# A change to a kernel

A Trainium2 kernel in Tile. Each change is traced through the code before it is run; then its result is given, and at the end why.

## The inputs

From the reference program:

~~~python
D_MODEL = 1024
BATCH = 1
SEQ = 512
DEPTH = 1
HEAD_DIM = 64
MOBA_HEADS = 8
NSA_HEADS = 8
NSA_GROUPS = 2
NSA_HPG = NSA_HEADS // NSA_GROUPS
N_HEADS_TOTAL = MOBA_HEADS + NSA_HEADS
MOBA_WIDTH = MOBA_HEADS * HEAD_DIM
NSA_WIDTH = NSA_HEADS * HEAD_DIM
NSA_KV_WIDTH = NSA_GROUPS * HEAD_DIM
MOBA_BLOCK = 256
MOBA_TOPK = 3
CMP_LEN = 32
CMP_STRIDE = 16
CMP_HIDDEN = 256
SEL_BLOCK = 64
SEL_TOPN = 16
WINDOW = 512
NUM_BUCKETS = 32
MAX_DISTANCE = 1024
Q_CHUNK = 64
EPS = 1e-6
NEG = -1e30
BIG = 1e30
SPLIT_SIZES = (MOBA_WIDTH, MOBA_WIDTH, MOBA_WIDTH, MOBA_WIDTH, NSA_WIDTH, NSA_KV_WIDTH, NSA_KV_WIDTH, NSA_KV_WIDTH, NSA_KV_WIDTH, NSA_KV_WIDTH, NSA_KV_WIDTH, 3 * NSA_HEADS, NSA_WIDTH, 2 * D_MODEL)
IN_WIDTH = sum(SPLIT_SIZES)
kernel_name = 'hybrid_moba_nsa_gated_block'
_drawn_inputs = setup_inputs
def setup_inputs(seed: int = 0) -> dict:
    key = jax.random.key(seed)
    ks = jax.random.split(key, 19)
    def normal(k, shape, s):
        return jax.random.normal(k, shape, jnp.float32) * s
    def gain(k, shape):
        return 1.0 + 0.1 * jax.random.normal(k, shape, jnp.float32)
    L = DEPTH
    flat = CMP_LEN * HEAD_DIM
    return {
        'x': normal(ks[0], (BATCH, SEQ, D_MODEL), 1.0),
        'norm_w': gain(ks[1], (L, D_MODEL)),
        'w_in': normal(ks[2], (L, D_MODEL, IN_WIDTH), D_MODEL ** -0.5),
        'q_norm_a': gain(ks[3], (L, HEAD_DIM)),
        'k_norm_a': gain(ks[4], (L, HEAD_DIM)),
        'q_norm_b': gain(ks[5], (L, HEAD_DIM)),
        'k_norm_cmp': gain(ks[6], (L, HEAD_DIM)),
        'k_norm_sel': gain(ks[7], (L, HEAD_DIM)),
        'k_norm_win': gain(ks[8], (L, HEAD_DIM)),
        'cmp_pos_k': normal(ks[9], (L, CMP_LEN, HEAD_DIM), 0.1),
        'cmp_w1_k': normal(ks[10], (L, flat, CMP_HIDDEN), flat ** -0.5),
        'cmp_w2_k': normal(ks[11], (L, CMP_HIDDEN, HEAD_DIM), CMP_HIDDEN ** -0.5),
        'cmp_pos_v': normal(ks[12], (L, CMP_LEN, HEAD_DIM), 0.1),
        'cmp_w1_v': normal(ks[13], (L, flat, CMP_HIDDEN), flat ** -0.5),
        'cmp_w2_v': normal(ks[14], (L, CMP_HIDDEN, HEAD_DIM), CMP_HIDDEN ** -0.5),
        'rel_bias': normal(ks[15], (NUM_BUCKETS, N_HEADS_TOTAL), 0.5),
        'w_branch_a': normal(ks[16], (L, MOBA_WIDTH, D_MODEL), MOBA_WIDTH ** -0.5),
        'w_branch_b': normal(ks[17], (L, NSA_WIDTH, D_MODEL), NSA_WIDTH ** -0.5),
        'w_out': normal(ks[18], (L, D_MODEL, D_MODEL), D_MODEL ** -0.5),
    }
def setup_inputs(seed=0):
    import zlib
    import numpy as np
    out = dict(_drawn_inputs(seed))
    spreads = {}
    factors = {'norm_w': 3.103,
     'q_norm_a': 8.0,
     'k_norm_a': 8.0,
     'q_norm_b': 8.0,
     'k_norm_cmp': 8.0,
     'k_norm_sel': 8.0,
     'k_norm_win': 8.0,
     'cmp_pos_k': 8.0,
     'cmp_pos_v': 7.002}
    for name, (base, spread) in spreads.items():
        noise = np.random.default_rng([zlib.crc32(name.encode()), seed]).standard_normal(out[name].shape)
        drawn = base * np.exp(spread * noise) if base else spread * noise
        out[name] = jnp.asarray(drawn.astype(out[name].dtype))
    for name, factor in factors.items():
        out[name] = (out[name] * factor).astype(out[name].dtype)
    return out
~~~

## The kernel

This version passes the check below. Parts that the changes do not touch are left out, as marked.

~~~python
import heapq
import itertools
from collections import deque
from contextlib import ExitStack
import numpy as np
import concourse.bass as bass
import concourse.tile as tile
from concourse import mybir
from concourse._compat import with_exitstack
F32 = mybir.dt.float32
F32R = mybir.dt.float32r
AF = mybir.ActivationFunctionType
ALU = mybir.AluOpType
AX = mybir.AxisListType
S = 512
D = 1024
DH = 64
P = 128
NT = S // P
KT = D // P
NEG = -1e30
EPS = 1e-6
TW = 640
NG = 16
C32 = 32
CMPH = 256
COFF, NCST = {}, 0
for _n, _w in (("ident", P), ("ii", DH), ("cmask", NT * C32), ("rowv", NT), ("hmask", 2), ("pos", 32), ("w2", 256)):
# ... lines 29 to 37 stand in the diff
DX = 6.5e3
DSUM = 6.5e3
NRAW = 6
SCRATCH = 2048
NWARM = 44
LAT = 60
SHARE_A = 1.0
SHARE_F = 1.1
SHARE_C = 1.0
# ... lines 47 to 50 left out
QA, KA_, VA, ZA, QB, KC, VC, KSL, VSL, KWN, VWN, GB, ZB, GM = (
# ... lines 52 to 65 left out
def tok_layout():
    lay, n = {}, 0
    for name, cols in tok_pieces().items():
        kk = WT // len(cols)
# ... lines 70 to 73 left out
def hybrid_kernel(ctx: ExitStack, tc: tile.TileContext, x, x0, xT, wtok, wchan, wgate, gains, w1,
                  relone, wbr, wout, consts, out):
    nc = tc.nc
    cp = ctx.enter_context(tc.tile_pool(name="cp", bufs=1))
    wp = ctx.enter_context(tc.tile_pool(name="wp", bufs=NW))
    pg = ctx.enter_context(tc.tile_pool(name="pg", bufs=2, space=bass.MemoryType.PSUM))
    pss = ctx.enter_context(tc.tile_pool(name="pss", bufs=2, space=bass.MemoryType.PSUM))
    pst = ctx.enter_context(tc.tile_pool(name="pst", bufs=3, space=bass.MemoryType.PSUM))
    pso = ctx.enter_context(tc.tile_pool(name="pso", bufs=1, space=bass.MemoryType.PSUM))
    drp = ctx.enter_context(tc.tile_pool(name="drp", bufs=1, space=bass.MemoryType.DRAM))
# ... lines 84 to 86 left out
    def nm(s):
        uid[0] += 1
        return f"{s}{uid[0]}"
    now = [0.0]
    heap, seq = [], itertools.count()
    free = {"A": 1900.0, "D": 0.0, "P": 800.0, "Q": 400.0}
    OUT = {"A": 105, "D": 85, "P": 30}
    done, marked = {}, {}
    ap_ = ctx.enter_context(tc.tile_pool(name="att", bufs=NATT))
    sp = ctx.enter_context(tc.tile_pool(name="sp", bufs=2))
    RES = {"g": (pg, 2), "s": (pss, 2), "t": (pst, 3), "o": (pso, 1), "sb": (sp, 3), "gmt": (sp, 3), "nraw": (sp, 2),
           "ph": (sp, 3), "P": (sp, 2), "p0": (sp, 2), "T": (sp, 2), "pf": (sp, 2)}
    held = {k: [] for k in RES}
# ... lines 100 to 107 left out
    def cd(n):
        return 65 + 1.045 * n
# ... lines 110 to 113 left out
    def either(n):
        return {"d": cd(n), "P": cg(n)}
    def ends(k, t, n):
        t = max(t, free[k.upper()])
        if k in lock:
            o = lock["d" if k == "P" else "P"]
            return max(t + n, o + n - 55 if o > t else 0.0)
        return (max(t, lock["d"]) if k == "p" else t) + n
    class Chain:
        def __init__(c, t=None, held=False):
            c.t = now[0] if t is None else t
            c.q = deque()
            c.held = held
        def start(c, t):
            c.t, c.held = t, False
            if c.q:
                c.push()
        def push(c):
            heapq.heappush(heap, (c.t, next(seq), c))
        def do(c, cost, fn, frees=None, slot=None):
            c.q.append((cost, fn, frees, slot))
            if len(c.q) == 1 and not c.held:
                c.push()
            return c
        def mark(c, *names):
            def f():
                for n in names:
                    done[n] = c.t
                    for fn in marked.pop(n, ()):
# ... lines 143 to 145 left out
        def after_mark(name, fn):
            if name in done:
                fn()
            else:
                marked.setdefault(name, []).append(fn)
        def call(c, fn):
            return c.do(None, fn)
        def step(c):
            cost, fn, frees, slot = c.q[0]
            if slot:
                t = room(slot)()
                if t is None:
                    waiters[slot].append(c)
                    return
                if t > c.t:
                    c.t = t
                    c.push()
                    return
            if cost is None:
                fn()
            else:
                end, k = min((ends(k, c.t, n), k) for k, n in cost.items())
                if k in lock:
                    lock[k] = end
                free[k.upper()] = end
                c.t = end + OUT[k.upper()] + LAT
                fn(ENG[k])
            if frees is not None:
                release(frees() if callable(frees) else frees, c.t)
            c.q.popleft()
            if c.q:
                c.push()
        def ready(c):
            return None if c.q or c.held else c.t
    def dma(dst, src, n, t=None):
        nc.sync.dma_start(out=dst, in_=src)
        free["Q"] = max(free["Q"], (now[0] if t is None else t) + 1000) + max(450, n * P / 360)
        return free["Q"] + 1000
    def run_until(t):
        now[0] = max(now[0], t)
        while heap and heap[0][0] <= now[0]:
            heapq.heappop(heap)[2].step()
    def alloc(tag, name, shape=(P, 512), dt=F32):
        pool, n = RES[tag]
        t = pool.tile(list(shape), dt, name=nm(name), tag=tag, bufs=n)
        keep.append(t)
        h = held[tag]
        if len(h) >= n:
            h.remove(min((z for z in h if z[0] is not None), key=lambda z: z[0]))
        owner[id(t)] = o = [None, tag]
        h.append(o)
        return t
    def psum(tag, name, dt=F32):
        return alloc(tag, name, dt=dt)
    def release(t, when=None):
        o = owner[id(t)]
        o[0] = now[0] if when is None else when
        for c in waiters[o[1]]:
            c.t = max(c.t, o[0])
            c.push()
        waiters[o[1]].clear()
    def room(*tags):
        def f():
            r = 0.0
            for tag in tags:
                if len(held[tag]) >= RES[tag][1]:
                    t = [z[0] for z in held[tag] if z[0] is not None]
# ... lines 213 to 217 left out
    def need(*names):
        def f():
            t = [done.get(n) for n in names]
            return None if None in t else max(t)
        return f
    def all_of(*chains):
        def f():
            t = [c.ready() for c in chains]
            return None if None in t else max(t)
        return f
    class Stream:
        def __init__(w, raws, bufs, hi, lo):
            w.raws, w.bufs, w.mk_hi, w.mk_lo = raws, bufs, hi, lo
            w.raw, w.out, w.chain, w.i, w.loaded, w.freed = {}, {}, {}, 0, 0, 0
        def load(w, force=False):
            i = w.loaded
            if i < len(w.raws) and i - w.freed < (NRAW if force else w.bufs):
                src, n = w.raws[i]
                t = wp.tile([P, WT], F32, name=nm("wr"), tag="wraw", bufs=NRAW)[:, :n]
                w.raw[i] = t, dma(t, src, 4 * n)
                w.loaded += 1
        def used(w):
            w.freed += 1
            while w.loaded < len(w.raws) and w.loaded - w.freed < w.bufs:
                w.load()
        def split(w, upto):
            while len(w.chain) < min(upto, len(w.raws)):
                i = len(w.chain)
                if w.loaded <= i:
                    assert w.loaded - w.freed < NRAW
                    w.load(True)
                raw, t = w.raw[i]
                n = w.raws[i][1]
                hi, lo = w.mk_hi(i)[:, :n], w.mk_lo(i)[:, :n]
                w.out[i] = hi, lo
                c = w.chain[i] = Chain(max(now[0], t))
                def f(e, hi=hi, raw=raw):
                    if e is nc.scalar:
                        e.copy(hi, raw)
                    else:
                        e.tensor_scalar(hi, raw, 1.0, 1.0, op0=ALU.mult, op1=ALU.mult)
                c.do({"A": ca(n), "P": 78 + n}, f).mark((w, 0, i))
                c.do(either(n), lambda e, hi=hi, lo=lo, raw=raw: e.tensor_sub(lo, raw, hi.bitcast(F32))).mark((w, 1, i))
                c.call(w.used)
        def take(w, n, width):
            w.split(w.i + n)
            r = []
            for i in range(w.i, w.i + n):
                hi, lo = w.out.pop(i)
                r += [(hi[:, k:k + width], lo[:, k:k + width], w.chain[i])
                      for k in range(0, hi.shape[-1], width)]
            w.i += n
            return r
    def mm3(dst, sts, mvs, rows=1, start=True, stop=True, again=False):
        n = len(sts)
        cost = cm(dst.shape[-1]) * rows
        for k in range(0, n, rows):
            ks = range(k, k + rows)
            cs = {id(z[2]): z[2] for i in ks for z in (sts[i], mvs[i]) if z[2]}.values()
            if cs:
                yield all_of(*cs)
            for a, b in ((0, 0), (1, 0), (0, 1)):
                for i in ks:
# ... lines 281 to 284 left out
    hh = cp.tile([P, KT, S], F32R, name="hh")
    hl = cp.tile([P, KT, S], F32R, name="hl")
# ... lines 287 to 316 left out
        c.do({"D": 70}, lambda e: e.tensor_scalar(v(ss), v(ss), 1.0 / n, EPS, op0=ALU.mult, op1=ALU.add))
        c.do({"p": 430 + 150 * w}, lambda e: e.tensor_tensor(v(dst), v(ss), mhalf[:parts, :w], op=ALU.pow))
    def att(name, dt=F32R):
        return ap_.tile([P, 512], dt, name=nm(name), tag="a")
# ... lines 321 to 326 left out
    now[0] = 700.0
    xat[0] = dma(first[:, :S + KT], x0, 2080)
    pw = pg.tile([P, 512], F32, name="pw", tag="g")
    for _ in range(NWARM):
# ... lines 331 to 341 left out
    def x_square(k):
# ... lines 343 to 346 left out
        def add():
# ... lines 348 to 359 left out
    def x_rms():
        yield need("sq")
        yield room("o")
        ps = psum("o", "pss")
# ... lines 364 to 367 left out
        c.do({"D": 70}, lambda e: e.tensor_scalar(rx, ps[:, :NT], 1.0 / D, EPS, op0=ALU.mult, op1=ALU.add), ps)
        c.do({"p": 1030}, lambda e: e.tensor_tensor(rx, rx, mhalf[:, :NT], op=ALU.pow))
        c.mark("rx").call(lambda: [fn() for fn in rx_todo])
# ... lines 371 to 373 left out
    def x_diag(c):
        c.call(lambda: setattr(c, "t", max(c.t, done["ident"])))
        c.do({"p": 160}, lambda e: e.tensor_scalar(nrx, rx, -1.0, 1.0, op0=ALU.mult, op1=ALU.mult))
        rh, rl = (cp.tile([P, NT], dt_, name=n_) for n_, dt_ in (("rxh", F32R), ("rxl", F32)))
        c.do({"p": 160}, lambda e: e.tensor_scalar(rh, rx, 1.0, 1.0, op0=ALU.mult, op1=ALU.mult))
        c.do({"D": 70}, lambda e: e.tensor_sub(rl, rx, rh.bitcast(F32)))
        for r in (rh.bitcast(F32), rl):
            d = att("dg")
            dg.append(d)
            c.do(either(512), lambda e, r=r, d=d: e.tensor_mul(
# ... lines 384 to 387 left out
    def x_rows():
        yield need("dg")
        yield room("t")
        ps = psum("t", "prx")
        for i in range(2):
            nc.tensor.matmul(ps, onesr, dg[i], start=(i == 0), stop=(i == 1))
        yield cm(S) * 2
        Chain(now[0] + 230).do({"A": 478}, lambda e: e.copy(R, ps), ps).mark("R")
    tlay, _ = tok_layout()
    cnames = list(chan_pieces())
    def tok_tiles(name):
        i0, nt, n, kk = tlay[name]
        return [(wtok[i0 + i][:, :kk * n], kk * n) for i in range(nt)]
    def chan_tiles(name):
        return [(wchan[cnames.index(name), i], 512) for i in range(2)]
    ORDER_T = ("v", "qk0", "kc", "qk1", "vc", "kb", "qb", "vb", "za0", "za1", "za2", "za3", "zb0", "zb1", "zb2", "zb3")
# ... lines 404 to 410 stand in the diff
    def operand(p_, w, j):
        s_ = wsum[w]
        return {1: lambda: quads(w)[0, j], 2: lambda: quads(w)[1, j], 4: lambda: quads(w)[3, j], 5: lambda: s_[0, j], 6: lambda: s_[1, j],
                3: lambda: s_[2, j], 7: lambda: s_[3, j]}[p_]()
    def sum_weights():
        flat = lambda z: z.rearrange("j p n -> (j p n)").rearrange("(r n) -> r n", n=2048)
        jobs = []
        for i in range(3):
            (a11, a12, a21, a22), (s1, s2, s4, s3) = ([flat(z[k]) for k in range(4)] for z in (quads(i), wsum[i]))
            jobs.append((((s1, a21), (s3, a21), (s2, a11), (s4, a12)), ((s1, a22), (s3, a11), (s2, s1), (s4, s2))))
        def copy(t, z):
            Chain(t).call(lambda: nc.scalar.dma_start(out=z[0], in_=z[1], max_dma_last_dim=2048))
        def add(t, z):
            for r in range(2):
                Chain(t + DSUM * r).call(lambda r=r: nc.gpsimd.dma_start(
                    out=z[0][r * 64:r * 64 + 64], in_=z[1][r * 64:r * 64 + 64], accum_op=ALU.add, max_dma_last_dim=2048))
        for i in range(3):
# ... lines 428 to 435 stand in the diff
            tiles += [(operand(p_, 0, j), 512) for p_ in (1, 2)] + last4 + [(operand(p_, 0, j), 512) for p_ in (5, 6, 3, 7)]
            last4 = [(operand(4, 0, j), 512)]
    tiles += last4
    for j in range(4):
        for p_ in (1, 2, 5, 6, 3, 7):
            tiles.append((operand(p_, 1, j), 512))
        tiles += [(wbr[j, 1], 512), (operand(4, 1, j), 512), (wbr[j + 4, 1], 512)]
    for p_, c in [(p_, c) for p_ in (1, 2) for c in range(2)] + [(p_, c) for c in range(2) for p_ in (5, 6, 3, 7, 4)]:
        tiles += [(operand(p_, 2, 2 * c + i), 512) for i in range(2)]
    from_att = set()
    for n_ in ORDER_T:
        if n_ in tlay and tlay[n_][1] == KT:
            o_ = sum(len(tok_tiles(z)) if z in tlay else 2 for z in ORDER_T[:ORDER_T.index(n_)])
            from_att |= set(range(o_, o_ + KT, 2))
    W = Stream(tiles, NRAW - 1, lambda i: att("wh") if i in from_att else wp.tile([P, WT], F32R, name=nm("wh"), tag="whi"),
               lambda i: att("wl") if i in from_att else wp.tile([P, WT], F32R, name=nm("wl"), tag="wlo"))
    W1 = Stream([(w1[kv, q], 512) for kv in range(2) for q in range(8)], 1, lambda i: att("vh"), lambda i: att("vl"))
    def ahead(f):
        W.split(W.i + min(4, int(f * 4 + 0.8)))
    def gemm_tok(name, emit, tags="gggg"):
        _, nt, n, kk = tlay[name]
        ws = []
        for t in range(NT):
            yield room(tags[t])
            ps = psum(tags[t], "pgt")
            for k in range(KT):
# ... lines 462 to 464 left out
                h = hh[:, k, t * P:(t + 1) * P], hl[:, k, t * P:(t + 1) * P], None
# ... lines 466 to 471 left out
    def more(n, used):
        i = W.i
        while i < W.i + n:
            used += i not in from_att
            if used > NW:
# ... lines 477 to 479 left out
    def gemm_first(name, emit, tags="ggss"):
        n = tlay[name][2]
        ps = [psum(tag, "pgf") for tag in tags]
        for k in range(KT):
            w = W.take(1, n)[0]
            W.split(W.i + 2) if k < 5 else more(k, 4)
            for a, b in ((0, 0), (1, 0), (0, 1)):
                yield need(f"xl{k}" if a else f"xh{k}")
                if b or not a:
                    yield need((W, b, k))
                for t in range(NT):
                    nc.tensor.matmul(ps[t][:, :n], (hl if a else hh)[:, k, t * P:(t + 1) * P], w[b],
# ... lines 492 to 500 left out
        ps = psum("g", "pgc")
# ... lines 502 to 513 left out
    def split(ch, dst, src, frees=None):
# ... lines 515 to 538 left out
    def proj_norm(name, gi, tags="gggg"):
        toks[name] = [None] * NT
        def emit(t, ps):
            toks[name][t] = att(name, F32)
            ch = Chain(now[0] + 230)
            if name == "kb":
                e_ = sp.tile([P, 24], F32, name=nm("ge"), tag="ge", bufs=4)
                ch.do({"A": 164}, lambda e: e.activation(e_, ps[:, 256:280], AF.Exp, scale=nrx[:, t:t + 1]))
            norm(ch, toks[name][t], ps, t, 4 if name == "kb" else 8, gi)
            if name == "kb":
                def g1(e):
# ... lines 550 to 563 left out
                ch.do({"D": 396}, lambda e, dst=dst, src=src, r=r: e.scalar_tensor_tensor(
                    dst[:, :, 1, :], src, r, dst[:, :, 0, :].bitcast(F32), op0=ALU.mult, op1=ALU.subtract),
                    ps if i == len(outs) - 1 else None)
# ... lines 567 to 577 left out
        ps = psum("t", "pR")
# ... lines 579 to 582 left out
        c.do({"D": 598}, lambda e: e.tensor_copy(rt[:, :S], ps), ps)
# ... lines 584 to 588 left out
    def load_bias(h):
        T = alloc("T", "T")
# ... lines 591 to 648 left out
        ch = Chain(now[0] + 230)
        ch.do({"A": 160}, lambda e: e.activation(t1, u, AF.Square))
        ch.do({"D": 200}, lambda e: e.tensor_scalar(t1, t1, 0.044715, 1.0, op0=ALU.mult, op1=ALU.add))
        ch.do({"D": 200}, lambda e: e.tensor_mul(t1, t1, u))
        ch.do({"A": 200}, lambda e: e.activation(t1, t1, AF.Tanh, scale=0.7978845608028654))
        ch.do({"D": 200}, lambda e: e.scalar_tensor_tensor(t1, t1, 1.0, u, op0=ALU.add, op1=ALU.mult), ub)
# ... lines 655 to 658 left out
            ch.do({"D": 600}, lambda e: e.tensor_copy(
                G, t1.rearrange("p (q c) -> p q c", c=C32).unsqueeze(2).to_broadcast([P, 4, 4, C32])))
# ... lines 661 to 664 left out
        ps = psum("t", "pk2")
# ... lines 666 to 673 left out
        ch = Chain(now[0] + 230)
        ch.do({"D": 135}, lambda e: e.tensor_scalar_mul(kr, ps[:64, :64], 0.5), ps)
        ch.do({"A": 220}, lambda e: e.activation(sq, kr, AF.Square, accum_out=ss))
        rsqrt_mean(ch, r, ss, DH, 1, 64)
        ch.do({"D": 135}, lambda e: e.scalar_tensor_tensor(kh[:, 0, :], kr, r, gn[:64, 3, :], op0=ALU.mult,
                                                           op1=ALU.mult))
        ch.do({"D": 135}, lambda e: e.tensor_copy(kh[:, 1, :], kh[:, 0, :]))
# ... lines 681 to 686 left out
        ch = Chain(now[0] + 230).do({"A": 130}, lambda e: e.copy(kcs[:, :, 0, :], kp))
        ch.do({"D": 132}, lambda e: e.tensor_sub(kcs[:, :, 1, :], kp, kcs[:, :, 0, :].bitcast(F32)), pt).mark("cmpk")
    vz = []
    def compress_v2(G):
        yield room("t")
        ps = psum("t", "pv2")
# ... lines 693 to 699 left out
        vh = sp.tile([P, 2, 2, DH], F32R, name="vh", tag="c9", bufs=1)
        vt = att("vz").rearrange("p (g i d) -> p g i d", g=2, i=2)
        vz.extend(vt[:, g] for g in range(2))
        ch = Chain(now[0] + 230)
        ch.do({"D": 200}, lambda e: e.tensor_scalar_mul(vr, ps[:, :P].rearrange("p (g d) -> p g d", g=2), 0.5), ps)
        split(ch, vh, vr)
        for g in range(2):
            ch.do({"D": 335}, lambda e, g=g: e.tensor_mul(
                vz[g], vh[:, g].rearrange("p s d -> p (s d)").bitcast(F32).unsqueeze(1).to_broadcast([P, 2, P]),
                hmask.unsqueeze(2).to_broadcast([P, 2, P])))
# ... lines 710 to 728 left out
            c.do({"D": 602}, lambda e, r=r, z=z: e.tensor_sub(z[64:128, :], pt[64 * r:64 * r + 64, :], z[0:64, :].bitcast(F32)),
                 pt if r else None)
# ... lines 731 to 737 left out
        for r, (ks, kx) in enumerate(kk):
            for i in range(2):
                c.do({"A": 478}, lambda e, r=r, z=ks[64 * i:64 * i + 64, :]: e.copy(z, pt[64 * r:64 * r + 64, :]))
        for r, (ks, kx) in enumerate(kk):
            c.do({"D": 602}, lambda e, r=r, ks=ks, kx=kx: e.tensor_sub(
                kx[0:64, :], pt[64 * r:64 * r + 64, :], ks[0:64, :].bitcast(F32)), pt if r else None)
        for r, (ks, kx) in enumerate(kk):
# ... lines 745 to 753 left out
    class Unit:
        def __init__(u, q, ks, v, T, gate, first, last, before=None, after=None):
            u.q, u.ks, u.v, u.T, u.gate = q, ks, v, T, gate
            u.first, u.last, u.before, u.after = first, last, before, after
            u.c, u.p = {}, {}
            u.p0 = u.st = u.mate = u.both = None
# ... lines 760 to 763 left out
        def start(u):
            yield room("P")
            u.pb = alloc("P", "P", (P, 1280))
        def qk(u, b):
# ... lines 768 to 770 left out
            T, tt = u.T()
            two = b == 0 and u.mate is not None
            if two:
                w, kc = u.both()
                ks, kx = (w[:, i, :, :].rearrange("p b c -> p (b c)") for i in range(2))
# ... lines 776 to 792 left out
        def bias(u, c, b, sps, frees, T, last=False):
# ... lines 794 to 813 left out
            c.do({"P": 315 + 0.834 * L}, lambda e: e.tensor_scalar(pv(), pv(), st[:, 2, b:b + 1], g, op0=ALU.mult,
                                                                   op1=ALU.mult))
# ... lines 816 to 835 left out
                ch.do({"D": cd(w)}, lambda e: e.tensor_sub(z["w"][1], pt[:, :w], z["w"][0].bitcast(F32)), pt)
# ... lines 837 to 872 left out
        ch = Chain(now[0] + 230)
# ... lines 874 to 884 left out
    def y_try(k):
        if ("ys",) + k in done and ("zs",) + k in done:
            y, z, hi, lo = ys[k], zs[k], att("yh"), att("yl")
# ... lines 888 to 893 left out
    def moba_units():
        us, qs, ks = [], [], [[], []]
# ... lines 896 to 911 left out
    def nsa_units(g):
        us = []
        box = {"q": [], "k": kbox[g], "c": []}
        def pre0():
# ... lines 916 to 937 left out
                c.do({"D": 200}, lambda e, sv=sv, i=i: e.tensor_add(sc[:, i], sv[:, :, 0, :], cmask))
                c.do({"D": 200}, lambda e, sv=sv, i=i: e.tensor_add(sc[:, i], sc[:, i], sv[:, :, 1, :]), sps)
# ... lines 940 to 943 left out
            den = sp.tile([P, 16], F32, name=nm("cd"), tag="cd")
            d4 = den.rearrange("p (i b) -> p i b", b=NT)
            z = {}
            gc = gate[:, 12 * g:12 * g + 12, :].rearrange("p (i k) b -> p i k b", k=3)
# ... lines 948 to 952 left out
            cc.do({"D": 80}, lambda e: e.tensor_mul(d4, d4, rowv.unsqueeze(1).to_broadcast([P, 4, NT])))
            cc.do({"D": 80}, lambda e: e.tensor_mul(d4, d4, gc[:, :, 0, :]))
# ... lines 955 to 1006 left out
    def attention():
# ... lines 1008 to 1028 left out
        prev = None
        for n in range(len(units) + 1):
# ... lines 1031 to 1034 left out
            for s in range(NT):
                if u:
                    yield from u.qk(NT - 1 - s)
                if prev:
                    yield from prev.tr(s)
                    if s > 1:
                        yield from prev.pv(s - 2)
# ... lines 1042 to 1045 left out
            if prev:
                yield from prev.pv(2)
                yield from prev.pv(3)
            prev = u
        done["att"] = now[0]
    def zgate(m, j):
        z = zs[m, j] = att("zs", F32)
        def emit(ps):
            b = {}
            def f(e):
                b["t"] = alloc("gmt", "th")
                e.activation(b["t"], z, AF.Tanh, scale=0.5)
            ch = Chain(now[0] + 230).do({"D": 602}, lambda e: e.tensor_mul(z, ps, R), ps)
            ch.do({"A": ca(512)}, f, None, "gmt")
            ch.do({"d": 602}, lambda e: e.scalar_tensor_tensor(z, b["t"], 1.0, z, op0=ALU.add, op1=ALU.mult),
                  lambda: b["t"])
            ch.mark(("zs", m, j)).call(lambda: y_try((m, j)))
        yield from gemm_chan(f"z{m}{j}", emit)
    gms, pa = {}, {}
    def gmgate(j):
        t = att("gm", F32)
# ... lines 1067 to 1074 stand in the diff
        c, d = Chain(held=True), Chain(held=True)
        c.do(either(256), lambda e: e.tensor_sub(ta[:, h[0]], x1[:, h[0]], x1[:, h[1]]))
        c.do(either(256), lambda e: e.tensor_add(ta[:, h[1]], x2[:, h[1]], ta[:, h[0]]))
        c.call(lambda: d.start(c.t))
        d.do(either(256), lambda e: e.tensor_sub(tb[:, h[0]], x2[:, h[1]], x1[:, h[1]]))
        d.do(either(256), lambda e: e.tensor_sub(tb[:, h[1]], ta[:, h[1]], x2[:, h[0]]))
        return c, d
    def hi_lo(c, z, hi, lo, neg):
        n = z.shape[-1]
        if neg:
            c.do({"A": 93 + ca(n)}, lambda e: e.activation(hi, z, AF.Copy, scale=-1.0))
            c.do({"d": cd(n)}, lambda e: e.scalar_tensor_tensor(lo, z, -1.0, hi.bitcast(F32), op0=ALU.mult, op1=ALU.subtract))
        else:
            c.do({"A": ca(n)}, lambda e: e.copy(hi, z))
            c.do(either(n), lambda e: e.tensor_sub(lo, z, hi.bitcast(F32)))
    TX = {}
    T1 = {}
    def xrows(k):
        return xT[(k - 1) * P:k * P, :] if k else x0[:, :S]
    def t1_try(k):
        if "zall" in done and ("ta", k) in done:
            T1[k].start(max(done["zall"], done["ta", k]))
    def x_again(ks):
        h = (slice(0, 256), slice(256, 512))
        for k in ks:
            xs = []
            for i in range(2):
                t = att("xa", F32)
                c = Chain(dma(t, xrows(k + 4 * i), 2048))
                c.do({"A": 613}, lambda e, t=t, k=k, i=i: e.activation(t, t, AF.Copy, scale=wcol[:, k + 4 * i:k + 4 * i + 1]))
                xs.append((t, c))
            (x1, c1), (x2, c2) = xs
            ta, tb = att("ta", F32), att("tb", F32)
            t2, hi, lo = (att("th") for _ in range(3))
            c, d = x_sums(x1, x2, ta, tb)
            c.mark(("ta", k)).call(lambda k=k: t1_try(k))
            hi_lo(c, ta[:, h[1]], t2[:, h[0]], t2[:, h[1]], 1)
            TX[2, k] = t2[:, h[0]], t2[:, h[1]], c
            hi_lo(d, tb, hi, lo, 0)
            for n_ in range(2):
                TX[n_ + 3, k] = hi[:, h[n_]], lo[:, h[n_]], d
            T1[k] = Chain(held=True)
            hi_lo(T1[k], ta[:, h[0]], hh[:, k, h[1]], hl[:, k, h[1]], 0)
            TX[1, k] = hh[:, k, h[1]], hl[:, k, h[1]], T1[k]
            c2.call(lambda c=c, c1=c1, c2=c2, t=now[0] + DX * (k - ks[0]): c.start(max(c1.t, c2.t, t)))
    def gate_pair(w, j):
        t1, t2 = att("gm", F32), att("gm", F32)
        h = (slice(0, 256), slice(256, 512))
        raw = lambda k0, s: [(hh[:, k0 + k, s], hl[:, k0 + k, s], None) for k in range(4)]
        ps, ch, b = {}, {}, {}
        def run(p_, z_, first):
            ws = W.take(1, P)
            W.split(W.i + 4)
            if first:
                tag = dict(a="s", b="t", c="t")[z_]
                yield room(tag)
                ps[z_] = psum(tag, "pgw")
            if p_ < 4:
                mv = raw(*{1: (0, h[0]), 2: (4, h[0]), 3: (4, h[1])}[p_])
            else:
                mv = [TX[{5: 1, 6: 2, 7: 3, 4: 4}[p_], k] for k in range(4)]
            yield from mm3(ps[z_][:, :256], ws, mv, start=first, again=not first)
        def act(z_, name, col):
            def f(e):
                if name == "c1":
                    b["u"] = alloc("gmt", "cu")
                elif name == "c5":
                    b["v"] = alloc("gmt", "c5")
                b[name] = (b["u"] if name != "c5" else b["v"])[:, col]
                e.copy(b[name], ps[z_][:, :256])
            return Chain(now[0] + 230).do({"A": ca(256)}, f, None, "gmt" if name != "u2" else None)
        def end(k, t, c, scale):
            c.do({"A": ca(512)}, lambda e: e.activation(t, t, AF.Tanh, scale=scale))
            if w == 0:
                z = pa[k]
                c.do(dict(d=cd(512)), lambda e: e.scalar_tensor_tensor(z, t, 1.0, z, op0=ALU.add, op1=ALU.mult))
            gms[w, k] = pa[k] if w == 0 else t, c
        def one():
            yield from run(1, "a", True)
            ch["c1"] = c1 = act("a", "c1", h[0])
            yield from run(2, "c", True)
            ch["c"] = c = Chain(held=True)
            c1.call(lambda t=now[0] + 230: c.start(max(t, c1.t)))
            c.do({"D": cd(256)}, lambda e: e.tensor_add(t1[:, h[0]], b["c1"], ps["c"][:, :256]), lambda: ps["c"])
        def two():
            c1, c = ch["c1"], ch["c"]
            yield from run(5, "b", True)
            c5 = act("b", "c5", h[0])
            yield c1.ready
# ... lines 1164 to 1169 left out
            c.call(lambda: setattr(c, "t", max(c.t, t)))
            c.do({"D": cd(256)}, lambda e: e.tensor_add(t1[:, h[1]], b["u2"], ps["b"][:, :256]), lambda: ps["b"])
            c.call(lambda: release(b["u"], c.t))
            c.do(either(512), lambda e: e.tensor_mul(t1, t1, R))
            end(j, t1, c, 0.5)
            yield from run(7, "a", False)
            ch["c22"] = Chain(now[0] + 230).do({"D": cd(256)}, lambda e: e.tensor_add(t2[:, h[1]], b["c5"], ps["a"][:, :256]),
                                               lambda: b["v"])
        def three():
            yield ch["c22"].ready
            yield from run(4, "a", False)
            d = Chain(now[0] + 230).do({"D": cd(256)}, lambda e: e.tensor_mul(t2[:, h[0]], ps["a"][:, :256], R[:, h[0]]), lambda: ps["a"])
            d.do(either(256), lambda e: e.tensor_mul(t2[:, h[1]], t2[:, h[1]], R[:, h[1]]))
            end(j + 4, t2, d, -0.5)
        return one(), two(), three()
    def branch_a(j):
        ws = W.take(1, P)
        yield need(*((("y", "a", k) for k in range(4))))
        yield room("g")
        ps = psum("g", "pbr")
        i = 0
        for c in mm3(ps, ws, [yhl["a", k] for k in range(4)]):
            yield c
# ... lines 1193 to 1198 stand in the diff
        ws = W.take(1, P)
        yield need(*((("y", "ab"[w], k) for k in range(4))))
        yield room("g")
        ps = psum("g", "pbr")
        i = 0
# ... lines 1204 to 1208 left out
        g, gc = gms[w, j]
        ch = Chain(held=True)
        gc.call(lambda t=now[0] + 230: ch.start(max(t, gc.t)))
        return ch.do({"D": 602}, lambda e: e.scalar_tensor_tensor(g, g, 1.0, ps, op0=ALU.add, op1=ALU.mult), ps)
    def load_consts():
        c = Chain(dma(ident, consts[:, :P], 512))
        c.do({"P": 547}, lambda e: e.tensor_copy(identr, ident)).mark("ident")
        dma(gn, bass.AP(tensor=gains.tensor, offset=gains.offset, ap=[[0, P], [1, 6 * DH]]), 1536)
        o = alloc("P", "oh", (64, TW))
        c = Chain(dma(o, relone, 4 * TW))
        oh.extend((att("rel")[:64, :P], att("oh")[:64, :]))
        c.do({"A": ca(P)}, lambda e: e.copy(oh[0], o[:, :P]))
        c.do({"A": ca(512)}, lambda e: e.copy(oh[1], o[:, P:]))
        c.do({"D": cd(P)}, lambda e: e.tensor_sub(oh[0][32:64, :], o[32:64, :P], oh[0][32:64, :].bitcast(F32)), o).mark("oh")
        t = dma(cst[:, P:], consts[:, P:], 2000)
        c = Chain(t)
        for i, k in ((0, 1), (2, 3), (2, 4), (2, 5)):
            c.do({"D": 102}, lambda e, i=i, k=k: e.scalar_tensor_tensor(gn[:, k, :], gn[:, i, :], 0.125, gn[:, k, :], op0=ALU.mult,
                                                                        op1=ALU.mult))
    def gemms():
# ... lines 1229 to 1238 left out
        yield from zgate("a", 2)
        yield from zgate("a", 3)
        yield from zgate("b", 0)
        yield from zgate("b", 1)
        yield from zgate("b", 2)
# ... lines 1244 to 1259 stand in the diff
        for j in PAIRS:
            one, two, three = gate_pair(0, j)
            yield from one
            yield from prev
            yield from two
            prev = three
        yield from prev
        fs = {}
        ms = [None] * 8
        def merge(j):
            ch = yield from branch(1, j)
            g0, g1, a, b = gms[0, j][0], gms[1, j][0], att("mh"), att("ml")
            ch.do(either(512), lambda e: e.tensor_add(g0, g0, g1))
            fs[j] = g0, ch.mark(("m", j))
            w_ = 256 if j < 4 else 512
            ch.do({"A": ca(w_)}, lambda e: e.copy(a[:, :w_], g0[:, :w_]))
            ch.do(either(w_), lambda e: e.tensor_sub(b[:, :w_], g0[:, :w_], a[:, :w_].bitcast(F32)))
            ms[j] = a, b, ch
            if j >= 4:
                m_sums(j - 4, fs)
        for j in range(4):
            one, two, three = gate_pair(1, j)
            yield from one
            yield from two
            yield from merge(j)
            yield from three
            if j == 3:
                for t in range(0, NT, 2):
                    yield room("P")
                    xp = alloc("P", "xr", (P, 1280))
                    for i in range(2):
# ... lines 1291 to 1295 left out
    def m_sums(k, fs):
        (x1, _), (x2, cx) = fs[k], fs[k + 4]
        h = (slice(0, 256), slice(256, 512))
        ta, tb = att("ma", F32), att("mb", F32)
        ts = [(z, att("mh"), att("ml")) for z in (ta, tb)]
        c, d = x_sums(x1, x2, ta, tb)
        for n_ in range(2):
            hi_lo(c, ta[:, h[n_]], ts[0][1][:, h[n_]], ts[0][2][:, h[n_]], n_)
        hi_lo(d, tb, ts[1][1], ts[1][2], 0)
# ... lines 1305 to 1307 left out
        for n_ in range(4):
            _, hi, lo = ts[n_ // 2]
            mt[n_ + 1, k] = hi, lo, (c, d)[n_ // 2], 256 * (n_ % 2)
    def last(ms, xr):
        for t in range(NT):
            xr[t, 1] = att("xr", F32)
            dma(xr[t, 1], x[t * P:(t + 1) * P, 512:], 2048)
        def st(p_, t):
            if p_ in (1, 2, 3):
                r, k0 = {1: (0, 0), 2: (0, 4), 3: (2, 4)}[p_]
# ... lines 1318 to 1320 left out
            for k in range(4):
                hi, lo, ch, o = mt[{5: 1, 6: 2, 7: 3, 4: 4}[p_], k]
                z = slice(o + t * P, o + (t + 1) * P)
                r.append((hi[:, z], lo[:, z], ch))
            return r
        ps, rd = {}, {}
        tags = {("a", 0): "ss", ("a", 1): "tt", ("b", 0): "to", ("c", 0): "to", ("b", 1): "gg", ("c", 1): "gg"}
        def add(c, z_, t, r, half, end=False, free=False):
            xv = xr[r, half][:, c * 256:(c + 1) * 256]
            src = ps[z_, c, t]
            ch = Chain(now[0] + 230).do({"D": 335}, lambda e: e.scalar_tensor_tensor(
                xv, src[:, :256], -0.25 if half else 0.25, xv, op0=ALU.mult, op1=ALU.add), src if free else None)
# ... lines 1333 to 1336 left out
        for c, p_, z_, first in ([(c, *z) for z in ((1, "a", True), (2, "c", True)) for c in range(2)] +
                                 [(c, *z) for c in range(2) for z in rest]):
            ws = W.take(2, 256)
            for t in range(2):
# ... lines 1341 to 1348 left out
                r, half, end, free = {1: (t, 0, False, False), 5: (t + 2, 1, False, False), 6: (t + 2, 0, False, False),
# ... lines 1350 to 1355 left out
    class Run:
        def __init__(r, gen, share):
            r.gen, r.share, r.vt, r.wait, r.live = gen, share, 0.0, lambda: 0.0, True
# ... lines 1359 to 1371 left out
    now[0] = 3500.0
    A, F, C, X = Run(attention(), SHARE_A), Run(gemms(), SHARE_F), Run(cmp(), SHARE_C), Run(x_rms(), 100.0)
    runs = [X, A, F, C]
    while any(r.live for r in runs):
        live = [r for r in runs if r.live]
        ws = [(r, r.wait()) for r in live]
# ... lines 1378 to 1389 left out
        elif callable(v):
            r.wait = v
        else:
            r.wait = lambda: 0.0
# ... lines 1394 to 1410 left out
    return onehot, dict(ident=ident, ii=ii, cmask=cmask.reshape(P, -1), rowv=rowv, hmask=hmask)
def _layout(inp):
# ... lines 1413 to 1419 left out
    ch = lambda w: w.reshape(-1, 4, P, P).transpose(0, 2, 1, 3).reshape(-1, P, 4 * P)
    wchan = np.stack([ch(w_in[:, c:c + P]) for c in chan_pieces().values()])
    wgate = w_in[:, GM:].reshape(2, 4, P, 2, 2, 4, P).transpose(3, 4, 0, 5, 2, 1, 6).reshape(2, 4, 4, P, 512)
# ... lines 1423 to 1426 left out
    w1 = np.stack([f[k][0].reshape(8, 2, P, CMPH).transpose(0, 2, 1, 3).reshape(8, P, 512)
                   for k in ("cmp_w1_k", "cmp_w1_v")])
    w2 = np.stack([f[k][0].reshape(2, P, DH).transpose(1, 0, 2) for k in ("cmp_w2_k", "cmp_w2_v")], 1)
    wbr = np.stack([np.concatenate([ch(f[k][0][:, j * P:(j + 1) * P]) for k in ("w_branch_a", "w_branch_b")], 0)
                    for j in range(8)])
    wo = f["w_out"][0].reshape(2, 2, 2, P, 2, 2, 256).transpose(4, 0, 5, 1, 3, 2, 6).reshape(4, 4, P, 512)
    onehot, cd = _consts()
    cd.update(pos=posT.reshape(P, -1), w2=w2.reshape(P, -1))
# ... lines 1435 to 1440 left out
def kernel(**inputs):
# ... lines 1442 to 1446 left out
    for name in _ORDER:
        a = lay[name]
        arrays[f"in_{name}"] = a
        args.append(nc.dram_tensor(f"in_{name}", a.shape, mybir.dt.from_np(a.dtype), kind="ExternalInput").ap())
    args.append(nc.dram_tensor("out_y", (S, D), F32, kind="ExternalOutput").ap())
# ... lines 1452 to 1455 left out
~~~

## The check

Each version is built for the chip and then run in the instruction-level simulator with its race detector on. The run must end, and the outputs must be finite and agree with the reference within bounds. A version can fail by a data race, a semaphore race, a deadlock, NaN or inf, wrong values, a read of memory that it has not written, or a refusal by the build. The simulator fills memory that was never written with NaN and refuses most reads of bytes that still belong to an earlier tile. Tile gives a tile its slot at its first write; tiles of one tag take their slots in the order in which the code first writes them, while other ready work may be reordered; a deadlock over slots is found when the kernel is built. The race detector takes semaphore waits and drains, with what follows from them, as order. Queue order serves between TensorE's matmuls and transposes, except in the row-tile case below; on another engine it does not order a compute instruction's write after an earlier compute instruction's read, whatever the distance. It also counts as data races, when nothing orders them, two engines on one PSUM bank and 32-partition quadrant, reads included; two matmuls from different row tiles of one tiling mode into one bank and quadrant; and two Pool instructions in which different Q7 cores both read or both write the same 16 partitions, the cores being counted from each operand's start partition. A wait on an engine's compute instruction covers its earlier compute instructions. Most reads of SBUF or PSUM bytes last written under another tensor's name are refused, padding included.

## Change 1, to the kernel above

~~~diff
--- before.py
+++ after.py
@@ -29,9 +29,9 @@
     COFF[_n] = (NCST, _w)
     NCST += _w
 POFF = [0, 128, 384, 768]
-WT = 560
-NATT = 46
-NW = 5
+WT = 512
+NATT = 43
+NW = 8
 AHEAD = 8
 TSUM = 176e3
 NORMAL = (0,)
@@ -404,7 +404,10 @@
     tiles = []
     for n_ in ORDER_T:
         tiles += tok_tiles(n_) if n_ in tlay else chan_tiles(n_)
-    tiles += [(wbr[j, 0], 512) for j in range(8)]
+    for j in NORMAL:
+        tiles += [(wgate[0, 2 * a + i, j], 512) for a in range(2) for i in range(2)]
+    for j in (*NORMAL, *(j + 4 for j in NORMAL), *(j for j in range(8) if j % 4 not in NORMAL)):
+        tiles.append((wbr[j, 0], 512))
     wsum = [drp.tile([4, 4, P, 512], F32, name=nm("wsum")) for _ in range(3)]
     def quads(w):
         return wgate[w] if w < 2 else wout
@@ -428,8 +431,6 @@
             for k in range(4):
                 copy(TSUM + 4 * DSUM * (3 * i) + 3 * DSUM * k - 0 * i, jobs[i][0][k])
                 add(TSUM + 4 * DSUM * (3 * i) + 3 * DSUM * k + DSUM, jobs[i][1][k])
-    for j in NORMAL:
-        tiles += [(wgate[0, 2 * a + i, j], 512) for a in range(2) for i in range(2)]
     last4 = []
     for j in range(4):
         if j not in NORMAL:
@@ -1067,8 +1068,7 @@
         def emit(ps):
             c = Chain(now[0] + 230).do({"D": 602}, lambda e: e.tensor_mul(t, ps, R), ps)
             c.do({"A": ca(512)}, lambda e: e.activation(t, t, AF.Tanh, scale=0.5))
-            c.do(dict(d=cd(512)), lambda e: e.scalar_tensor_tensor(pa[j], t, 1.0, pa[j], op0=ALU.add, op1=ALU.mult))
-            gms[0, j] = pa[j], c
+            gms[0, j] = t, c
         yield from gemm_chan(None, emit)
     def x_sums(x1, x2, ta, tb):
         h = (slice(0, 256), slice(256, 512))
@@ -1193,6 +1193,13 @@
             if not callable(c):
                 i += 1
                 ahead(i / 4)
+        if j % 4 in NORMAL:
+            g, gc = gms[0, j]
+            pa[j] = g
+            ch = Chain(held=True)
+            gc.call(lambda t=now[0] + 230: ch.start(max(t, gc.t)))
+            ch.do({"D": 602}, lambda e: e.scalar_tensor_tensor(g, g, 1.0, ps, op0=ALU.add, op1=ALU.mult), ps)
+            return
         z = pa[j] = att("pa", F32)
         Chain(now[0] + 230).do({"A": 478, "D": 602}, lambda e: copy_on(e, z, ps), ps)
     def branch(w, j):
@@ -1244,16 +1251,18 @@
         yield from zgate("b", 3)
         xr = {}
         ms = []
-        x_again((0, 1))
-        for j in range(8):
-            yield from branch_a(j)
-        x_again((2, 3))
         for j in NORMAL:
             yield from gmgate(j)
             yield from gmgate(j + 4)
         done["zall"] = now[0]
-        for k in range(4):
-            t1_try(k)
+        x_again((0, 1))
+        for j in NORMAL:
+            yield from branch_a(j)
+            yield from branch_a(j + 4)
+        for j in range(8):
+            if j % 4 not in NORMAL:
+                yield from branch_a(j)
+        x_again((2, 3))
         yield need("att")
         PAIRS = [j for j in range(4) if j not in NORMAL]
         prev = ()
~~~

### Trace

1. The hunks in order.
 - Constants: `WT` 560 to 512, `NATT` 46 to 43, `NW` 5 to 8. They size the `wraw`, `whi` and `wlo` tags, the `a` tag, and `tok_layout`.
 - Tile list: the four `wgate[0, ...]` tiles of `NORMAL` move ahead of `wbr[j, 0]`, whose order changes.
 - Their old place after `sum_weights` goes.
 - `gmgate`: the product with `pa[j]` goes, and `gms[0, j]` becomes the tanh tile `t`.
 - `branch_a`: for j = 0 and 4 it multiplies PSUM into that tile instead of copying to `pa`.
 - `gemms`: `gmgate` and `done["zall"]` come first, then `x_again((0, 1))`, the branches, and `x_again((2, 3))`. The loop over `t1_try` goes.

2. `WT`. `kk = WT // len(cols)`. The `kb` piece is 128 + 128 + 24 = 280 columns, as `ps[:, 256:280]` shows. At 560 it packed two k per tile (4 tiles); at 512 it packs one (8 tiles). A 512-wide piece keeps kk = 1, and a 256-wide or 128-wide piece keeps 2 or 4. `tok_tiles` cuts `[:, :kk * n]` = 280, and `take` steps `range(0, 280, 280)`, one entry per tile. Is any raw tile wider than 512? The products are 512 or less, and channel tiles are 512. None overflows `[P, WT]`. The host packing of `wtok` and the inner loop of `gemm_tok` are left out; other pieces already use kk = 1 through the same function.

3. `from_att` selects pieces with `tlay[n_][1] == KT`. `kb` now qualifies, so tiles 0, 2, 4, 6 of it take `att` slots (four hi, four lo) and 1, 3, 5, 7 take `whi` and `wlo`. `att` is `[P, 512]` in F32R by default, so `[:, :280]` fits and `hi.bitcast(F32)` holds.

4. Space, per partition. Old: (6 + 5 + 5) × 560 × 4 = 35840, plus 46 × 2048 = 94208, giving 130048. New: (6 + 8 + 8) × 2048 = 45056, plus 43 × 2048 = 88064, giving 133120. Growth is 3072 bytes. The pools `cp` and `sp` are partly left out, so the total cannot be formed. This stays a small open risk.

5. Does the stream order still match the takes? After `zb3` the list holds `wgate[0, 0, 0]`, `wgate[0, 1, 0]`, `wgate[0, 2, 0]`, `wgate[0, 3, 0]`. `gmgate(0)` then `gmgate(4)` consume two each through `gemm_chan`, the same pairing as before the move. Next come `wbr` for 0, then 4, then 1, 2, 3, 5, 6, 7. The calls are `branch_a(0)`, `branch_a(4)`, then j = 1, 2, 3, 5, 6, 7 under `j % 4 not in NORMAL`. First, middle (2) and last (7) agree. `x_again` takes nothing from `W`. The following tiles begin with `operand(1, 0, 1)`, the first take of `gate_pair(0, 1)`. Order holds.

6. The new arithmetic. Old: `pa = (tanh + 1) * pa` with `pa` copied from PSUM. New: `scalar_tensor_tensor(g, g, 1.0, ps, op0=ALU.add, op1=ALU.mult)`, the same value. It has one PSUM tensor input and an SBUF output, legal on VectorE by the Trainium skill's PSUM page, which allows at most one PSUM tensor input. `branch` uses this very form. Writing in place over `g` is elementwise at equal addresses.

7. Is `g` written by tanh before that read? `gc` is the chain of the multiply and the tanh. `gc.call(...)` queues behind both, and only then starts `ch`, which was made with `held=True`. The emission order is therefore tanh, then product, and Tile tracks the dependency. `gms[0, j]` is set in `emit`, and `gmgate` runs to its end before `branch_a(j)` is entered. `ps` is freed by the last argument of `ch.do`, so the `g` tag gets its bank back.

8. Who reads `pa[0]`, `pa[4]` and `gms[0, 0]` later? `end` reads `pa[k]` only for j in 1, 2, 3 and j + 4. `merge(0)` uses `gms[0, 0][0]`, which is the tile now holding the product. It waits on the chain from `branch(1, 0)`, not on the product's chain. Could the add be emitted earlier? The product is queued about 230 ns after `branch_a`'s matmuls, while the merge follows three gate pairs, and the heap pops by time. The later add comes after it.

9. `zall` earlier. `T1[k]` overwrites `hh[:, k, 256:512]` and `hl` likewise, for k = 0..3. The full-width readers are the projections, `zgate` and `gmgate`, all emitted before `done["zall"] = now[0]`. The branches read `yhl`, not `hh`. `gate_pair` reads `(0, h[0])`, `(4, h[0])`, `(4, h[1])` raw, never the overwritten quarter. With the writes traced after the reads, Tile adds the semaphores.

10. Does dropping the `t1_try` loop strand `T1`? `c.mark(("ta", k)).call(lambda k=k: t1_try(k))` runs with `zall` already in `done`, for k = 0, 1 and for 2, 3. `T1[k]` is assigned in the same synchronous body of `x_again`, while `c` is held, so the lookup finds it. `start` runs once per k. Every `T1` starts.

11. Slots of `a`: 43 instead of 46, with no `room` call guarding `att`. In the tail, j = 0 and 4 used a `gm` and a `pa` tile each; now one each, saving two. On the other side, the two `gm` tiles become live before the branches, and `kb` adds up to eight during its projection. With `zall` early, `ta` of k = 0, 1 no longer waits through all eight branches. A full pool delays the next first write; a deadlock needs the holders' readers to depend on that write or on work queued behind it. The `ta` readers (`hi_lo` into `hh` and `t2`) do not depend on branch results, so they drain. The attention peak is in omitted lines and cannot be counted.

12. `NW` = 8. `more` stops at `used > NW`, so lookahead grows. Can `assert w.loaded - w.freed < NRAW` fire? `ahead` and `gate_pair` ask for at most 4 past `W.i`, under 6 raws. The last lines of `more` are left out, so how it applies its bound is not visible. With more `whi` slots, the slots themselves only loosen.

13. Weighing. No printed line gives wrong values, a race or an unwritten read. The riskiest new access is the in-place product on `g`, closed by `gc.call(lambda t=now[0] + 230: ch.start(max(t, gc.t)))`. The early overwrite of `hh` is closed by the raw ranges in `gate_pair`. What remains is slot pressure from `NATT` = 43 (a deadlock at build), then space. Neither follows from printed lines, so the forecast is that the version passes.

Verdict before the run: it passes the check (chance of passing: 66 in 100).

### Result

The version deadlocked.

~~~text
DeadlockException: Deadlock detected!
Tile wr1432_5718 (needed by I-5719, InstDMACopy from kernel.py::181) is waiting for a slot of tag 'wraw' of pool 'wp' (bufs=6); all of that tag's slots are held by wr1414_5605, wr1416_5616, wr1420_5635, wr1424_5667, wr1427_5679, wr1430_5701.
Tile ml1403_5572 (needed by I-5666, InstTensorTensor from kernel.py::1089) is waiting for a slot of tag 'a' of pool 'att' (bufs=43); all of that tag's slots are held by gm1406_5575, ma1400_5569, mb1401_5570, mh1297_5096, mh1306_5142, mh1310_5146, mh1312_5148, mh1343_5308, mh1352_5355, mh1356_5359, mh1358_5361, mh1389_5520, mh1398_5567, mh1402_5571, ml1298_5097, ml1307_5143, ml1311_5147, ml1313_5149, ml1344_5309, ml1353_5356, ml1357_5360, ml1359_5362, ml1390_5521, ml1399_5568, pa1051_4068, pa1102_4237, pa1124_4314, th1130_4322, th1131_4323, th1137_4331, th1138_4332, th966_3767, th967_3768, th97 [cut]
If the tiles on a line above must be live at the same time, raise bufs= for their tag or give some of them another tag.
  line 1461, in kernel: with tile.TileContext(nc, schedule_with_timeline_sim=True) as tc:
~~~

## Trying a fix

`NATT` 46 to 43 set this off. `ml1403`, first lo tile of the third `m_sums`, finds all 43 `a` slots held. Before the cut at `th97` stand 11 mh and 10 ml tiles; the cut part likely holds the remaining `TX` halves and eight `yhl` tiles. The `th` tiles wait for `run(4, ...)`, which adds into the bank that `c22` reads first; `c22` first writes the second `gm` tile, whose slot comes after `ml1403` in program order. The weights behind it stall, so `wr1432` is a consequence. A repair can supply slots here. For j < 4, `merge` writes only 256 columns of each 512-wide `mh` and `ml`; both fit one tile. That saves three slots here, four later, adding no SBUF, whereas restoring 46 adds 6144 bytes per partition.

~~~diff
--- before.py
+++ after.py
@@ -1278,5 +1278,6 @@
         def merge(j):
             ch = yield from branch(1, j)
-            g0, g1, a, b = gms[0, j][0], gms[1, j][0], att("mh"), att("ml")
+            g0, g1, a = gms[0, j][0], gms[1, j][0], att("mh")
+            a, b = (a[:, :256], a[:, 256:]) if j < 4 else (a, att("ml"))
             ch.do(either(512), lambda e: e.tensor_add(g0, g0, g1))
             fs[j] = g0, ch.mark(("m", j))
~~~

At the stuck point 40 slots are held instead of 43, so `ml1403` and the two tiles after it fit. The third `m_sums` then finishes and returns `ma1400` and `mb1401`; `gm1407` gets a slot, and `run(4, ...)` can free the eight `th` halves. The views are disjoint and hold the same columns. Remaining risks are the left-out reader of `ms`, which likely slices within 256 columns, and a race that the deadlock hid. Chance of passing: 83 in 100.

The patched version passed the check.

The run confirms that freeing slots of tag `a` cures the deadlock; the patched version was not run on a chip. It keeps every line of the change and gives up only the separate release of the two halves for j < 4. The count of 40 held slots is not shown by the run. The cause says "The weights behind it stall", which rests partly on left-out lines. The forecast's `gm1407` is named in no message; it means `t2` of `gate_pair(1, 3)`.

## Why change 1 failed

The rule comes from the check's text: a tile takes its slot at its first write, and tiles of one tag are first written in code order. A tile whose last reader depends on a later first write of the same tag therefore cannot make room for an earlier one. Before the change, `NATT = 46` gave three more slots, as many as the packed merges of 0, 1 and 2 now return.

On a chip. The build stops while the instructions are being ordered, so no program exists and nothing reaches a chip.

The trace in hindsight. Step 11 went wrong. It held that "`j` = 0 and 4 used a `gm` and a `pa` tile each; now one each, saving two". The old `gm` tile was free after its multiply into `pa[j]`, and by the third `m_sums` the merges of 0 and 4 are done, so nothing is saved at that peak. It then tested only the `ta` readers and placed the peak among attention's omitted lines.

Most of the tail is printed: `merge` takes `mh` and `ml`, `m_sums` four more that are kept for `last`, beside the `x_again` tiles kept for `gate_pair(1, 3)`. A count there would have pointed to the shortage, though the calls of `merge` for j of 4 and above stand in left-out lines.

Step 13 named slot pressure as a leftover and dismissed it. The sums of step 4 are right.

To carry over. When a change cuts the `bufs` of a shared tag or keeps more of its tiles live, add up the live tiles at each phase that the code shows, including results kept for a later stage, rather than crediting savings from tiles already dead there. Then ask whether the holders' last readers need work queued behind the write that waits.
